# A change to a kernel

A Trainium2 kernel in raw Bass. Each change is traced through the code before it is run; then its result is given, and at the end why.

## The inputs

From the reference program:

~~~python
D_MODEL = 1024
BATCH = 1
SEQ = 128
DEPTH = 1
DEC_BATCH = 1
DEC_SEQ = 512
PAST_LEN = 256
GRID_W = 64
HEAD_DIM = 64
HEADS_A = 8
KV_HEADS_A = 2
GROUP_A = HEADS_A // KV_HEADS_A
HEADS_B = 4
VDIM_B = 2 * HEAD_DIM
WIDTH_A = HEADS_A * HEAD_DIM
WIDTH_B = HEADS_B * VDIM_B
N_EXPERTS = 16
EXPERT_DIM = 1024
CAPACITY_FACTOR = 2
Q_BLOCK = 128
ROPE_THETA = 10000.0
EPS = 1e-6
SPLIT_SIZES = (HEADS_A * HEAD_DIM, KV_HEADS_A * HEAD_DIM, KV_HEADS_A * HEAD_DIM,
               HEADS_B * 2 * HEAD_DIM, HEADS_B * 2 * HEAD_DIM, HEADS_B * VDIM_B,
               D_MODEL, D_MODEL)
IN_WIDTH = sum(SPLIT_SIZES)
kernel_name = 'hybrid_diffusion_gqa_diffattn_ecmoe_step'
~~~

The reference program's inputs, by name, type and shape:

~~~text
x_prompt: float32 [1, 128, 1024]
x_sample: float32 [1, 512, 1024]
cache_attn_k: float32 [1, 1, 256, 2, 64]
cache_attn_v: float32 [1, 1, 256, 2, 64]
cache_diff_k: float32 [1, 1, 256, 4, 2, 64]
cache_diff_v: float32 [1, 1, 256, 4, 128]
c: float32 [1, 1024]
c_ctx: float32 [1024]
w_mod: float32 [1, 1024, 6144]
b_mod: float32 [1, 6144]
g_attn_norm: float32 [1, 1024]
g_ffn_norm: float32 [1, 1024]
w_in: float32 [1, 1024, 4352]
g_q_norm: float32 [1, 64]
g_k_norm: float32 [1, 64]
lambda_q1: float32 [1, 4, 64]
lambda_k1: float32 [1, 4, 64]
lambda_q2: float32 [1, 4, 64]
lambda_k2: float32 [1, 4, 64]
g_diff_norm: float32 [1, 128]
w_branch_a: float32 [1, 512, 1024]
w_branch_b: float32 [1, 512, 1024]
w_out: float32 [1, 1024, 1024]
w_router: float32 [1, 1024, 16]
w_exp_gate: float32 [1, 16, 1024, 1024]
w_exp_up: float32 [1, 16, 1024, 1024]
w_exp_down: float32 [1, 16, 1024, 1024]
g_final: float32 [1024]
~~~

## The kernel

This version passes the check below. Parts that the changes do not touch are left out, as marked.

~~~python
from contextlib import ExitStack
import concourse.bass as bass
from concourse import mybir
F32 = mybir.dt.float32
F32R = mybir.dt.float32r
U32 = mybir.dt.uint32
ALU = mybir.AluOpType
ACT = mybir.ActivationFunctionType
AX = mybir.AxisListType
P = 128
D = 1024
KD = D // P
LAT, CTX = 512, 128
TOK = LAT + CTX
NT = TOK // P
NTL = LAT // P
PAST = 256
HD = 64
HA, KVA = 8, 2
HB = 4
MAPS = HA + 2 * HB
KMAPS = KVA + 2 * HB
KEYS = PAST + TOK
KT = KEYS // P
KTL = (PAST + LAT) // P
NE = 16
CAPL, CAPC = 2 * LAT // NE, 2 * CTX // NE
# ... lines 28 to 30 left out
NW = 512
CH = 2048
HALF = CH // 2
NRAW, NHL = 4, 6
ESLOT = 20
SETS = 3
# ... lines 37 to 39 left out
GEMMS = [("qa", 512, 8), ("qb", 512, 8), ("kv", 256, 8), ("kb", 512, 8), ("vb", 512, 8),
# ... lines 41 to 66 left out
def gemm_half(j, hh):
    return 2 * CHUNK["gemm", j, hh // 2] + hh % 2
# ... lines 69 to 71 left out
HALVES_B = gemm_half(5, 0)
SPLITS = [h for h in range(DENSE_HALVES) if STREAM[h // 2][0] == "gemm"]
SPLIT_OF = {h: n for n, h in enumerate(SPLITS)}
# ... lines 75 to 85 left out
MOD_COUNT = {e: 5 + n for n, e in enumerate(MOD_TURNS)}
# ... lines 87 to 97 left out
FIRST_CHUNK = {b: 4 * n for n, b in enumerate(EXPERT_BLOCKS)}
HEAD = [h for p in range(HA // 2) for h in (p, p + HA // 2)] + list(range(HA, MAPS))
# ... lines 100 to 141 stand in the diff
T_SELM, T_SELP = 1098, 1100
T_W = 1104
# ... lines 144 to 170 left out
def build(nc, x_prompt, x_sample, cache_attn_k, cache_attn_v, cache_diff_k, cache_diff_v, c, c_ctx,
# ... lines 172 to 175 left out
    ctx = ExitStack()
    with ctx:
        def sb(name, shape, dt=F32):
            return ctx.enter_context(nc.sbuf_tensor(name, shape, dt))
        def sem(name):
            return ctx.enter_context(nc.semaphore(name))
# ... lines 182 to 194 left out
        row_inv = sb("row_inv", [P, 8])
# ... lines 196 to 199 left out
        rows = sb("rows", [P, SETS, NE], U32)
# ... lines 201 to 205 left out
        def at(name, offset, shape, dt=F32):
            size = 4
            for n in shape[1:]:
                size *= n
            assert offset + size <= room, (name, offset + size, room)
            return nc.alloc_sbuf_tensor_at(name, shape, dt, offset=base + offset)
        NCH = len(STREAM)
        ident = tab[:, T_ID:T_ID + P]
# ... lines 214 to 216 left out
        one = tab[:, T_ONES:T_ONES + 1]
        RING = 151584
# ... lines 219 to 225 left out
        va_n = at("va_n", 76800, [P, KT, P])
        vb_n = at("vb_n", 83968, [P, KT, HB * P])
        x_n = at("x_n", 98304, [P, NT, D])
        q_n = at("q_n", 98304, [P, NT, MAPS, HD])
        T0 = 118784
# ... lines 231 to 238 left out
        k_n = at("k_n", T0 + 8192, [P, 2, KMAPS, 2, HD])
        k_ctx = at("k_ctx", T0 + 18432, [P, KMAPS, HD])
        vec = at("vec", T0 + 8192, [81, P])
        lam_w = at("lam_w", T0 + 8704, [P, 4, HB, HD])
# ... lines 243 to 256 stand in the diff
        yt_lo = at("yt_lo", 61440, [P, 8, TOK], F32R)
        mt_hi = at("mt_hi", 81920, [P, KD, TOK], F32R)
        mt_lo = at("mt_lo", 102400, [P, KD, TOK], F32R)
# ... lines 260 to 275 left out
        count = at("count", 5120, [NE, TOK])
# ... lines 277 to 298 left out
        early = [at(f"early{n}", o, [P, CH]) for n, o in enumerate((73728, 133120))]
# ... lines 300 to 314 left out
        y_lq = at("y_lq", 10240, [P, 2, 256])
        g_fin_q = at("g_fin_q", 12288, [P, 256])
# ... lines 317 to 322 stand in the diff
        x1_quarters = x1_dram.rearrange("t (q n) -> (t q) n", q=4)
        x2_quarters = x2_dram.rearrange("t g n -> (t g) n")
        ps = ctx.enter_context(nc.psum_tensor("ps", [P, 8 * 512], F32))
        def bank(b, lo=0, hi=512, rows=slice(None)):
            return ps[rows, 512 * b + lo:512 * b + hi]
# ... lines 328 to 335 left out
        s_ss = sem("s_ss"); s_rs = sem("s_rs"); s_xn = sem("s_xn"); s_xt = sem("s_xt")
        s_hth = sem("s_hth"); s_htl = sem("s_htl"); s_spill = sem("s_spill"); s_refill = sem("s_refill")
        s_acc = sem("s_acc"); s_free_d = sem("s_free_d"); s_free_a = sem("s_free_a")
        s_qsq = sem("s_qsq"); s_qss = sem("s_qss"); s_qrs = sem("s_qrs"); s_vah = sem("s_vah")
# ... lines 340 to 349 stand in the diff
        s_graw = [sem(f"s_graw{n}") for n in range(4)]; s_gacc = sem("s_gacc"); s_gate2 = sem("s_gate2")
        s_gb = sem("s_gb"); s_xr = sem("s_xr")
        s_x1 = sem("s_x1"); s_rawf = sem("s_rawf"); s_x1out = sem("s_x1out"); s_ss2 = sem("s_ss2"); s_rs2 = sem("s_rs2")
        s_xf = sem("s_xf"); s_x2t = sem("s_x2t"); s_x0 = sem("s_x0")
# ... lines 354 to 356 left out
        s_quarter = sem("s_quarter"); s_affp = sem("s_affp"); s_x2out = sem("s_x2out")
        s_xgd = [sem("s_xgd0"), sem("s_xgd1")]; s_xgt = sem("s_xgt"); s_xe = sem("s_xe"); s_xe0 = sem("s_xe0"); s_xt0 = sem("s_xt0"); s_xg0 = [sem(f"s_xg0{v}") for v in range(SETS)]
        s_silu2 = sem("s_silu2"); s_hm = sem("s_hm"); s_ht2 = sem("s_ht2")
        s_front = sem("s_front"); s_xl2 = sem("s_xrows"); s_last = sem("s_last"); s_lss = sem("s_lss")
# ... lines 361 to 367 stand in the diff
        def rope(eng, x, heads, t, tmp):
            cos = tab2[:, T_COS - T_KEPT + 64 * t:T_COS - T_KEPT + 64 * t + 64]
            sin = tab2[:, T_SIN - T_KEPT + 64 * t:T_SIN - T_KEPT + 64 * t + 64]
            n = heads * HD
# ... lines 372 to 382 left out
        for kind, j, q in STREAM:
# ... lines 384 to 390 left out
            name, n, kt = GEMMS[j]
            if name in W_IN_COL:
                per = CH // n
# ... lines 394 to 411 left out
        def raw_half(tensor, h):
            cols = slice((h % 2) * HALF, (h % 2 + 1) * HALF)
# ... lines 414 to 422 left out
        def split_hi(act, h):
            if h % 2 == 0:
                if h // 2 == FIRST:
                    act.wait_ge(s_rawf, 16)
                else:
                    act.wait_ge(s_raw[(h // 2) % NRAW], raw_count[h // 2])
            n = SPLIT_OF[h]
            if n >= NHL:
                act.wait_ge(s_half, SPLITS[n - NHL] + 1)
            act.activation(w_hi[:, n % NHL, :], raw_half(raw, h), ACT.Copy).then_inc(s_hi, 1)
        def split_lo(dve, h):
            n = SPLIT_OF[h]
            dve.wait_ge(s_hi, n + 1)
            dve.tensor_tensor(raw_half(raw_lo, h), raw_half(raw, h), w_hi[:, n % NHL, :].bitcast(F32), ALU.subtract)\
               .then_inc(s_lo, 1)
        def key_maps(group):
            kind, _, g = group
# ... lines 440 to 474 stand in the diff
            if t < NT - 1:
                eng.wait_ge(s_acc, (NT - 1) * j + t + 1)
            else:
                eng.wait_ge(s_half, gemm_half(j, halves_of(j) - 1) + 1)
# ... lines 479 to 492 left out
        def _(sp):
# ... lines 494 to 498 left out
            for n in LOADS:
                parts = chunks[n]
                if n == CHUNK["gemm", 14, 1]:
                    sp.wait_ge(s_half, gemm_half(11, 3) + 1)
# ... lines 503 to 526 stand in the diff
                    continue
                if n >= NRAW:
                    last_use = n - NRAW if n - NRAW != FIRST else n - 2 * NRAW
                    sp.wait_ge(s_half, 2 * last_use + 2)
                for rows, src in parts:
                    k = src.shape[1]
                    if STREAM[n][0] == "part":
                        dst = raw[rows, n % NRAW, :].rearrange("p (k s n) -> p k s n", k=k, s=2)
# ... lines 535 to 589 left out
            for t in range(NTL):
                sp.wait_ge(s_fy, t + 2)
                sp.dma_start(ys[t], x_f[:, t, :]).then_inc(s_yout, 16)
            sp.wait_ge(s_yout, 16 * NTL)
            sp.wait_ge(s_lout, 48)
            sp.wait_ge(s_out, 32)
        def expert_raw(c):
            return 16 * (c // ESLOT + 1)
        def paired_of(h):
            return h.rearrange("p (c j a) -> p c j a", j=2, a=32)
        def pairs_of(b):
            return b.rearrange("p (c a j) -> p c j a", j=2, a=32)
        @block.tensor
        def _(pe):
            def product(j, stat_hi, stat_lo, after_half=None, before_half=None, before_tile=None):
                nh = halves_of(j)
                _, n, kt = GEMMS[j]
                per = HALF // n
                for hh in range(0 if j else 3, nh):
                    h = gemm_half(j, hh)
                    if before_half and (j, hh) != (5, 0):
                        before_half(hh)
# ... lines 612 to 619 stand in the diff
                        after_half(0)
                        continue
                    for t in range(NT):
# ... lines 623 to 629 left out
                        for kk in range(per):
                            k = per * hh + kk
                            first, last = k == 0, k == kt - 1
# ... lines 633 to 739 left out
            def hth(k, tt):
                return ht[:, HT_HI[k], tt]
            def htl(k, tt):
                return ht[:, HT_LO[k], tt]
# ... lines 744 to 750 stand in the diff
                elif u == "ctx":
                    pe.wait_ge(s_free_a, 2 * NT)
                else:
# ... lines 754 to 760 stand in the diff
                    sources = [k_cache[:, x, :, :] for x in key_maps(group)]
                else:
                    sources = [k_n[:, u - 1, x, :, :] for x in key_maps(group)]
                for i, src in enumerate(sources):
                    mm = pe.transpose(bank(6 + n % 2, i * P, (i + 1) * P), src.rearrange("p a d -> p (a d)"), ident)
                mm.then_inc(s_ktr, 1)
# ... lines 767 to 793 left out
            first_step(3).then_inc(s_half, 4 // 2)
            first_step(4)
            first_step(5).then_inc(s_half, 1)
# ... lines 797 to 827 stand in the diff
                tt = slice(t * P, (t + 1) * P)
                if t < NTL:
                    for f in range(2):
                        rows = slice(HD * f, HD * f + HD)
                        mm = pe.matmul(bank(b + f, 0, KEY_PAIRS * P), q_t[rows, m % 4, tt], keys_t[rows, x, :],
                                       start=True, stop=True)
                else:
# ... lines 835 to 879 stand in the diff
                hi, lo = hi_half(h, NW)[:, k, :], lo_half(h, NW)[:, k, :]
                for t in tiles:
                    b, tt = bank(product_bank(5, t)), slice(t * P, (t + 1) * P)
                    pe.matmul(b, hth(k, tt), hi, start=(k == 0), stop=False)
# ... lines 884 to 933 stand in the diff
                  .then_inc(s_yms, 1)
# ... lines 935 to 962 left out
            for j in range(5, 15):
                name = GN[j]
                def before_tile(hh, t):
# ... lines 966 to 970 left out
                        turn(TURNS[j, hh, t])
# ... lines 972 to 978 stand in the diff
                    if j in (6, 8):
                        pe.wait_ge(s_yl, 4 if j == 6 else 8)
                    o = 0 if name[1] == "a" else 4
                    product(j, lambda k, tt: yt_hi[:, o + k, tt], lambda k, tt: yt_lo[:, o + k, tt],
# ... lines 983 to 1088 left out
        def _(act):
# ... lines 1090 to 1094 left out
            end_b = HALVES_B
# ... lines 1096 to 1119 left out
            act.dma_start(ht_dram.bitcast(F32), ht[:, 0:SPILLED, :].bitcast(F32)).then_inc(s_spill, 16)
            def key_copy(group):
# ... lines 1122 to 1127 stand in the diff
                    maps = key_maps(group)
                    dst = keys_t[:, maps[0]:maps[-1] + 1, u * P:(u + 1) * P]
                act.activation(dst, bank(6 + n % 2, 0, dst.shape[1] * P).rearrange("p (m c) -> p m c", c=P), ACT.Copy)\
                   .then_inc(s_kev, 1)
            def lead(j, stop, begin=0):
                for hh in range(begin, halves_of(j)):
                    h = gemm_half(j, hh) + 2
                    if h < stop:
                        split_hi(act, h)
# ... lines 1137 to 1160 left out
            lead(2, end_b)
            for t in range(NT):
                square_of(2, t, P)
# ... lines 1164 to 1178 stand in the diff
                    if hh == 3:
# ... lines 1180 to 1207 stand in the diff
                    dst = dst.rearrange("p (a b) -> p a b", a=2)
# ... lines 1209 to 1238 stand in the diff
                act.activation(y_sq[:, h % 2, :], y_t[:, 4 + h, :], ACT.Square).then_inc(s_ysq, 1)
            def mean_of_head(h):
# ... lines 1241 to 1377 left out
        def _(dve):
# ... lines 1379 to 1453 left out
            def lead(j, stop, begin=0):
                for hh in range(begin, halves_of(j)):
                    h = gemm_half(j, hh) + 2
                    if h < stop:
                        split_lo(dve, h)
# ... lines 1459 to 1522 left out
            dve.wait_ge(s_half, HALVES_B)
            def row_max(s):
                _, t = UNITS[s]
                dve.wait_ge(s_sc, s + 1)
                nm = neg_max[:, s % 8:s % 8 + 1]
                if t < NTL:
                    src = ps[:, 1024 * (s % 2):1024 * (s % 2) + 1024].rearrange("p (a b) -> p a b", a=2)
                    dve.tensor_reduce(nm, src[:, :, 0:384], AX.XY, ALU.max, negate=True).then_inc(s_max, 1)
                else:
                    dve.tensor_reduce(nm, bank(2 * (s % 2), 0, P), AX.X, ALU.max, negate=True).then_inc(s_max, 1)
            def inverse_sums(i):
# ... lines 1534 to 1572 stand in the diff
                dve.tensor_tensor(yt_lo[:, i, :], y_t[:, i, :], yt_hi[:, i, :].bitcast(F32), ALU.subtract)\
                   .then_inc(s_yl, 1)
# ... lines 1575 to 1609 left out
            def residual_of(j, t):
                cols = slice((j - 13) * NW, (j - 12) * NW)
# ... lines 1612 to 1879 left out
        def _(pool):
# ... lines 1881 to 1938 left out
                pool.sem_inc(s_kan, 1)
            pool.wait_ge(s_free_a, 2 * NT)
            pool.dma_start(new_attn_k[0, 0], k_ctx[:, 0:KVA, :]).then_inc(s_kout, 16)
            pool.dma_start(new_diff_k[0, 0].rearrange("p h i d -> p (h i d)"),
                           k_ctx[:, KVA:, :].rearrange("p m d -> p (m d)")).then_inc(s_kout, 16)
            pool.dma_start(new_attn_v[0, 0].rearrange("p h d -> p (h d)"), va_n[:, 2 + NTL, :]).then_inc(s_out, 16)
            pool.wait_ge(s_free_a, 3 * NT)
            pool.dma_start(new_diff_v[0, 0].rearrange("p h d -> p (h d)"), vb_n[:, 2 + NTL, :]).then_inc(s_out, 16)
            for i, (p, t) in enumerate(PUS):
                cols, o = KTL * P if t < NTL else P, 2 * i % 8
                a, b = prob_row(2 * i)[:, 0:cols], prob_row(2 * i + 1)[:, 0:cols]
                g = 2 * HB + p - PLAIN
                pool.wait_ge(s_inv, i + 1)
                if p < PLAIN:
# ... lines 1953 to 1960 stand in the diff
                pool.dma_start(gate1[:, v, :], b_mod[:, 2 * D:3 * D].to_broadcast([P, D])).then_inc(s_gb, 16)
            pool.wait_ge(s_half, gemm_half(12, 1) + 1)
# ... lines 1963 to 2057 left out
def kernel(**inputs):
# ... lines 2059 to 2064 left out
    for name in _INS:
        a = _np.ascontiguousarray(inputs[name])
        arrays[f"in_{name}_dram"] = a
        args.append(nc.dram_tensor(f"in_{name}_dram", a.shape, _mybir.dt.from_np(a.dtype), kind="ExternalInput").ap())
    a = table_of_constants()
    arrays["in_constants_dram"] = a
    args.append(nc.dram_tensor("in_constants_dram", a.shape, _mybir.dt.float32, kind="ExternalInput").ap())
    for i, shape in enumerate(_OUTS):
        args.append(nc.dram_tensor(f"out_{i}_dram", shape, _mybir.dt.float32, kind="ExternalOutput").ap())
# ... lines 2074 to 2076 left out
~~~

## The check

Each version is built for the chip and then run in the instruction-level simulator with its race detector on. The run must end, and the outputs must be finite and agree with the reference within bounds. A version can fail by a data race, a semaphore race, a deadlock, NaN or inf, wrong values, a read of memory that it has not written, or a refusal by the build. The simulator fills memory that was never written with NaN and refuses most reads of bytes that still belong to an earlier tile.

## Change 1, to the kernel above

~~~diff
--- before.py
+++ after.py
@@ -100,42 +100,27 @@
 PAIRS = MAPS // 2
 UNITS = [(2 * p + i, t) for p in range(PAIRS) for t in range(NT) for i in range(2)]
 U_LAST = {m: max(s for s, u in enumerate(UNITS) if u[0] == m) for m in range(MAPS)}
-LAG = 2
-PREP = {m: max(-1, NT * (m // 2) - 4 + m % 2) for m in range(MAPS)}
-QUERY_SLOTS = {PREP[m] for m in range(2, MAPS)}
 PUS = [(p, t) for p in range(PAIRS) for t in range(NT)]
 PLAIN = PAIRS - HB
-BLOCKS = [(p, b) for p in range(PAIRS) for b in range(3)]
-BLK_OF = {i: BLOCKS.index((p, min(t // 2, 2))) for i, (p, t) in enumerate(PUS)}
-BLK_END = {BLK_OF[i]: i for i in range(len(PUS))}
-SLOTS = len(PUS) + LAG + 3
-PIECES, Q_PIECES, P_PIECES = [], {}, {}
-for _i in range(-1, SLOTS):
-    for _m in range(MAPS):
-        if PREP[_m] == _i:
-            Q_PIECES[_m] = []
-            for _part in range(2):
-                Q_PIECES[_m].append(len(PIECES))
-                PIECES.append(("q", _m, _part))
-    if 0 <= _i - LAG < len(PUS):
-        _p, _t = PUS[_i - LAG]
-        P_PIECES[_i - LAG] = []
-        _tiles = range((KTL if _t < NTL else 1) * (2 if _p < PLAIN else 1))
-        for _o in range(0, len(_tiles), 4):
-            P_PIECES[_i - LAG].append(len(PIECES))
-            PIECES.append(("dve" if _o == 8 else "act", _i - LAG, _tiles[_o:_o + 4]))
+VALUE_PARTS = 3
+TURNED = []
+for _p, _t in PUS:
+    TURNED.append((TURNED[-1] if TURNED else 0) + (2 if _p < PLAIN else 1))
+KB, KBL = KEYS // 32, (PAST + LAT) // 32
 HT_HI = [2 * (KD - 1 - _k) for _k in range(KD)]
 HT_LO = [2 * (KD - 1 - _k) + 1 for _k in range(KD)]
-SPILLED = 3
-def pieces_before(kind, n):
-    return sum(1 for p in PIECES[:n + 1] if p[0] == kind)
+SPILLED = 10
 KEY_PAIRS = 3
 V_TILE = [0, 2, 3, 1, 4, 5]
-KEY_GROUPS = [("a", 0, 0), ("b", 0, 0), ("b", 0, 1), ("a", 1, 0), ("a", 2, 0), ("a", "ctx", 0), ("b", "ctx", 0),
-              ("b", 1, 0), ("b", 1, 1), ("b", 2, 0), ("b", 2, 1)]
+KEY_GROUPS = [("a", 0, 0), ("b", 0, 0), ("b", 0, 1), ("q", 0, 0), ("q", 1, 0), ("a", 1, 0), ("q", 2, 0), ("a", 2, 0),
+              ("q", 3, 0), ("q", 0, 1), ("a", "ctx", 0), ("q", 4, 0), ("q", 5, 0), ("q", 6, 0), ("q", 7, 0), ("q", 4, 1),
+              ("b", "ctx", 0), ("b", 1, 0), ("b", 1, 1), ("b", 2, 0), ("b", 2, 1)]
 KEY_AT = {_e: _n for _n, _e in enumerate(KEY_GROUPS)}
-KB_KEYS = {1: ("a", 1, 0), 2: ("a", 2, 0), 3: ("a", "ctx", 0)}
-VB_KEYS = {(2, 1): ("b", "ctx", 0), (2, 4): ("b", 1, 0), (3, 0): ("b", 1, 1), (3, 1): ("b", 2, 0), (3, 2): ("b", 2, 1)}
+Q_GROUPS = [_e for _e in KEY_GROUPS if _e[0] == "q"]
+KB_KEYS = {0: [("q", 0, 0), ("q", 1, 0)], 1: [("a", 1, 0), ("q", 2, 0)], 2: [("a", 2, 0), ("q", 3, 0)],
+           3: [("q", 0, 1), ("a", "ctx", 0)]}
+VB_KEYS = {(0, 0): ("q", 4, 0), (0, 3): ("q", 5, 0), (1, 1): ("q", 6, 0), (1, 3): ("q", 7, 0), (2, 0): ("q", 4, 1),
+           (2, 1): ("b", "ctx", 0), (2, 4): ("b", 1, 0), (3, 0): ("b", 1, 1), (3, 1): ("b", 2, 0), (3, 2): ("b", 2, 1)}
 T_ID, T_IOTA, T_SLAT, T_SCTX, T_EPS, T_NH, T_ONES = 0, 128, 192, 193, 194, 195, 196
 T_KEPT = 200
 T_SB, T_MEAN, T_COS, T_SIN = 202, 458, 586, 842
@@ -243,14 +228,13 @@
         k_raw = at("k_raw", T0 + 20992, [P, 2, KMAPS, HD])
         k_cache = at("k_cache", 71680, [P, KMAPS, 2, HD])
         tab2 = at("tab2", T0 + 29184, [P, T_W - T_KEPT])
-        probs = [at(f"probs{n}", o, [P, KTL * P]) for n, o in enumerate((0, 69120, 72192, 3072, T0 + 20992, T0 + 24064))]
+        probs = [at(f"probs{n}", 98304 + 3072 * n, [P, KTL * P]) for n in range(6)]
         q_t = at("q_t", 58880, [P, 4, TOK])
-        q_first = at("q_first", T0, [P, NT, 2, HD])
-        q_second = at("q_second", 80384, [P, NT, 2, HD])
+        q_stage = at("q_stage", 58880, [P, 4, LAT])
+        v_rep = [at("v_rep0", 69120, [P, KB, P]), at("v_rep1", 83968, [P, KB, P])]
+        p_t = [at("p_t0", RING + 8192, [P, 2, NTL, KBL, 32]), at("p_t1", 0, [P, 2, NTL, KBL, 32])]
+        p_ctx = at("p_ctx", T0 + 27136, [P, 2, 2, KB - KBL, 32])
         y_t = at("y_t", T0, [P, 8, TOK])
-        p_t = at("p_t", RING + 8192, [P, 2, 2 * KTL, 2 * P])
-        p_ctx = at("p_ctx", T0 + 27136, [P, 2, P])
-        q_third = at("q_third", T0 + 17920, [P, NT, 2, HD])
         y_sq = at("y_sq", 102400, [P, 2, TOK])
         y_rms = at("y_rms", 107520, [P, 2, TOK])
         yt_hi = at("yt_hi", 40960, [P, 8, TOK], F32R)
@@ -317,6 +301,8 @@
         quad_sum = at("quad_sum", 13312, [P, 4, 32])
         sq_lq = at("sq_lq", 13824, [P, 256])
         ht_dram = nc.dram_tensor("ht_dram", [P, SPILLED, TOK], F32R).ap()
+        q_dram = nc.dram_tensor("q_dram", [MAPS, HD, TOK], F32).ap()
+        v_dram = nc.dram_tensor("v_dram", [KEYS, 1 + HB, P], F32).ap()
         x1_dram = nc.dram_tensor("x1_dram", [TOK, D], F32).ap()
         x2_dram = nc.dram_tensor("x2_dram", [TOK + CAPC, 4, QROW], F32).ap()
         mods_dram = nc.dram_tensor("mods_dram", [D, 4], F32).ap()
@@ -340,10 +326,10 @@
         s_dve = sem("s_dve"); s_pool = sem("s_pool");
         s_qn = sem("s_qn"); s_kan = sem("s_kan"); s_ktr = sem("s_ktr"); s_kev = sem("s_kev")
         s_kc = sem("s_kc"); s_kpair = sem("s_kpair"); s_vc = sem("s_vc"); s_vac = sem("s_vac")
-        s_qt = sem("s_qt")
+        s_qt = sem("s_qt"); s_qst = sem("s_qst"); s_vst = sem("s_vst"); s_vrep = sem("s_vrep")
         s_sc = sem("s_sc"); s_max = sem("s_max"); s_exp = sem("s_exp");
         s_nrm = sem("s_nrm"); s_inv = sem("s_inv"); s_second = sem("s_second"); s_comb = sem("s_comb"); s_ptr = sem("s_ptr")
-        s_ph = sem("s_ph"); s_pl = sem("s_pl"); s_pv = sem("s_pv"); s_oev = sem("s_oev");
+        s_pv = sem("s_pv"); s_oev = sem("s_oev");
         s_ysq = sem("s_ysq"); s_yms = sem("s_yms"); s_yn = sem("s_yn")
         s_yh = sem("s_yh"); s_yl = sem("s_yl")
         s_mrg = sem("s_mrg"); s_mtr = sem("s_mtr"); s_mth = sem("s_mth"); s_mtl = sem("s_mtl")
@@ -361,7 +347,7 @@
         s_lrs = sem("s_lrs"); s_lout = sem("s_lout")
         s_fss = sem("s_fss"); s_frs = sem("s_frs"); s_fy = sem("s_fy")
         s_out = sem("s_out"); s_kout = sem("s_kout"); s_htf = sem("s_htf"); s_kn = sem("s_kn")
-        s_q2 = [sem("s_q2a"), sem("s_q2b")]; s_yme = sem("s_yme");
+        s_yme = sem("s_yme");
         block = ctx.enter_context(nc.Block())
         def gain(eng, x, heads, which):
             return eng.tensor_tensor(x, x, g_qk[:, which, :].unsqueeze(1).broadcast_to([P, heads, HD]), ALU.mult)
@@ -440,35 +426,20 @@
             return range(KVA) if kind == "a" else range(KVA + 4 * g, KVA + 4 * g + 4)
         def own_keys(t, a, b):
             return k_n[:, t % 2, a:b, t // 2, :] if t < NTL else k_ctx[:, a:b, :]
-        def two_of(m):
-            return q_second if m % 2 else q_third if m else q_first
         def key_map(m):
             return HEAD[m] // (HA // KVA) if m < HA else KVA + m - HA
         def prob_row(s):
             return probs[s % 6]
-        def turn_bank(n, cols):
-            return bank(4 + n % 3, 0, cols)
-        def prob_part(i, n):
-            _, t = PUS[i]
-            tiles = PIECES[n][2]
-            src = turn_bank(n, len(tiles) * P).rearrange("p (b c) -> p b c", c=P)
-            if t == NTL:
-                return p_ctx[:, 0:len(tiles), :], src
-            o = (t % 2) * P
-            return p_t[:, t // 2, tiles[0]:tiles[-1] + 1, o:o + P], src
-        def query_part(dst, m, part):
-            n = Q_PIECES[m][part]
-            cols = slice(0, LAT) if part == 0 else slice(LAT, TOK)
-            return dst[:, m % 4, cols], turn_bank(n, cols.stop - cols.start)
-        def prob_buffer_free(eng, s):
-            u = s - 6
-            i = u // 2
+        def wait_turned(eng, s):
+            i = s // 2
             if PUS[i][0] < PLAIN:
-                eng.wait_ge(s_ptr, P_PIECES[i][-1 if u % 2 else len(P_PIECES[i]) // 2] + 1)
-            elif u % 2:
-                eng.wait_ge(s_comb, i - PLAIN * NT + 1)
+                eng.wait_ge(s_ptr, TURNED[i] - 1 + s % 2)
             else:
-                eng.wait_ge(s_ptr, P_PIECES[i][-1] + 1)
+                eng.wait_ge(s_ptr, TURNED[i])
+        def values_of(p):
+            return (p + 1) % 2 if p >= PLAIN else 0
+        def values_loaded(p):
+            return 64 * (1 if p < PLAIN else p - PLAIN + 2)
         def product_bank(j, t):
             return (NT * j + t - (1 if j >= 5 else 0)) % NB6
         def wait_product(eng, j, t):
@@ -503,24 +474,52 @@
                     for q in range(4):
                         gate_chunk(q)
                 if n == HALVES_B // 2 + 3:
-                    for m in range(MAPS):
-                        if m == 0:
-                            sp.wait_ge(s_qn, NT)
-                            sp.wait_ge(s_qss, 2 * NT)
-                        elif m > 1:
-                            if m == 2:
-                                sp.wait_ge(s_half, HALVES_B)
-                                sp.wait_ge(s_kout, 32)
-                            sp.wait_ge(s_ptr, Q_PIECES[m - 2][-1] + 1)
-                        if m == HA:
-                            sp.wait_ge(s_qn, NT + NTL)
-                            sp.wait_ge(s_free_a, NT)
-                        for v in range(2):
-                            sp.dma_start(two_of(m)[:, :, v, :], q_n[:, :, HEAD[m], :]).then_inc(s_q2[m % 2], 16)
+                    def load_query(m):
+                        if m >= 4:
+                            sp.wait_ge(s_sc, U_LAST[m - 4] + 1)
+                        if m % 2 == 0 and m:
+                            sp.wait_ge(s_qt, 32 * m)
+                        for f in range(2):
+                            sp.dma_start(q_t[HD * f:HD * f + HD, m % 4, :], q_dram[HEAD[m]]).then_inc(s_qt, 16)
+                    def store_values(src, h):
+                        n = src.shape[2] // P
+                        for tile, at_tile, count in ((0, 0, 1), (1, 3, 1), (2, 1, 2), (4, 4, 3)):
+                            dst = v_dram[at_tile * P:(at_tile + count) * P, h:h + n, :]
+                            sp.dma_start(dst.rearrange("(t p) h n -> p t (h n)", p=P), src[:, tile:tile + count, :])\
+                              .then_inc(s_vst, 16)
+                    def load_values(p):
+                        h = 1 + p - PLAIN if p >= PLAIN else 0
+                        if p:
+                            sp.wait_ge(s_vrep, values_loaded(p) - 64)
+                        for a in range(4):
+                            sp.dma_start(v_rep[values_of(p)][32 * a:32 * a + 32, :, :],
+                                         v_dram[:, h, :].rearrange("(b c) n -> c b n", c=32)).then_inc(s_vrep, 16)
+                    sp.wait_ge(s_vah, NT)
+                    sp.wait_ge(s_vac, 16)
+                    store_values(va_n, 0)
+                    sp.wait_ge(s_qst, 16 * len(Q_GROUPS))
+                    for m in range(4):
+                        load_query(m)
+                    sp.wait_ge(s_vst, 64)
+                    sp.wait_ge(s_out, 16)
+                    sp.wait_ge(s_kev, 3)
+                    load_values(0)
+                    sp.wait_ge(s_free_a, 3 * NT)
+                    sp.wait_ge(s_vc, 16)
+                    store_values(vb_n, 1)
+                    sp.wait_ge(s_vst, 128)
+                    sp.wait_ge(s_out, 32)
+                    load_values(PLAIN)
+                    for p in range(2, PAIRS):
+                        load_query(2 * p)
+                        load_query(2 * p + 1)
+                        if PLAIN < p:
+                            sp.wait_ge(s_pv, p - 1)
+                            load_values(p)
                     sp.wait_ge(s_spill, 16)
-                    sp.wait_ge(s_ptr, len(PIECES))
+                    sp.wait_ge(s_pv, PAIRS - 1)
                     sp.dma_start(ht[:, 0:SPILLED, :].bitcast(F32), ht_dram.bitcast(F32)).then_inc(s_refill, 16)
-                    sp.wait_ge(s_pv, len(BLOCKS))
+                    sp.wait_ge(s_pv, PAIRS)
                 if n == FIRST:
                     (rows, src), = parts
                     sp.dma_start(raw_first.rearrange("p (k n) -> p k n", k=src.shape[1]), src).then_inc(s_rawf, 16)
@@ -612,8 +611,7 @@
                     pe.wait_ge(s_lo, SPLIT_OF[h] + 1)
                     hi, lo = hi_half(h, n), lo_half(h, n)
                     if (j, hh) == (5, 0):
-                        pe.wait_ge(s_ph, pieces_before("act", len(PIECES) - 1))
-                        pe.wait_ge(s_pl, pieces_before("dve", len(PIECES) - 1))
+                        pe.wait_ge(s_oev, PAIRS)
                         first_gates(0, (NT - 1,))
                         before_half(0)
                         first_gates(1, range(NT)).then_inc(s_half, 1)
@@ -744,7 +742,11 @@
             def turn_keys(group):
                 n = KEY_AT[group]
                 kind, u, g = group
-                if u == 0:
+                if kind == "q":
+                    pe.wait_ge(s_qn, NT if u < 4 else NT + NTL)
+                    if u >= 4 and g:
+                        pe.wait_ge(s_free_a, NT)
+                elif u == 0:
                     pe.wait_ge(s_kpair, 2)
                 elif kind == "a":
                     pe.wait_ge(s_kan, NT if u == "ctx" else u + 2)
@@ -754,7 +756,11 @@
                     pe.wait_ge(s_kn, u + 2)
                 if n >= 2:
                     pe.wait_ge(s_kev, n - 1)
-                if u == "ctx":
+                if kind == "q" and g:
+                    sources = [q_n[:, NTL, 2 * j:2 * j + 2, :] for j in range(u, u + 4)]
+                elif kind == "q":
+                    sources = [q_n[:, t, 2 * u:2 * u + 2, :] for t in range(NTL)]
+                elif u == "ctx":
                     maps = range(KVA) if kind == "a" else range(KVA, KMAPS)
                     sources = [k_ctx[:, x:x + 2, :] for x in maps[::2]]
                 elif u == 0:
@@ -797,31 +803,13 @@
             product(0, hth, htl, before_half=lambda hh: pe.wait_ge(s_htl, 2 * hh + 2))
             product(1, hth, htl, cached_keys)
             product(2, hth, htl)
-            product(3, hth, htl, lambda hh: turn_keys(KB_KEYS[hh]) if hh in KB_KEYS else None)
+            product(3, hth, htl, lambda hh: [turn_keys(group) for group in KB_KEYS[hh]])
             product(4, hth, htl, before_tile=lambda hh, t: turn_keys(VB_KEYS[hh, t]) if (hh, t) in VB_KEYS else None)
-            def piece_bank_free(n):
-                if n < 3:
-                    pe.wait_ge(s_kev, len(KEY_GROUPS))
-                elif PIECES[n - 3][0] == "act":
-                    pe.wait_ge(s_ph, pieces_before("act", n - 3))
-                elif PIECES[n - 3][0] == "dve":
-                    pe.wait_ge(s_pl, pieces_before("dve", n - 3))
-                else:
-                    pe.wait_ge(s_qt, pieces_before("q", n - 3))
-            def turn_queries(m):
-                pe.wait_ge(s_q2[m % 2], 32 * (m // 2 + 1))
-                for part in range(2):
-                    n = Q_PIECES[m][part]
-                    piece_bank_free(n)
-                    for v, t in enumerate(range(NTL) if part == 0 else (NTL,)):
-                        mm = pe.transpose(bank(4 + n % 3, v * P, (v + 1) * P),
-                                          two_of(m)[:, t, :, :].rearrange("p a d -> p (a d)"), ident)
-                    mm.then_inc(s_ptr, 1)
             def scores(s):
                 m, t = UNITS[s]
                 x = key_map(m)
-                if t in (0, NTL):
-                    pe.wait_ge(s_qt, pieces_before("q", Q_PIECES[m][t // NTL]))
+                if t == 0:
+                    pe.wait_ge(s_qt, 64 * (m // 2 + 1))
                 if s >= 2:
                     pe.wait_ge(s_exp, s - 1)
                 b = 2 * (s % 2)
@@ -835,45 +823,29 @@
                     rows = slice(HD * (x % 2), HD * (x % 2) + HD)
                     mm = pe.matmul(bank(b, 0, P), q_t[rows, m % 4, tt], keys_c[rows, x // 2, :], start=True, stop=True)
                 mm.then_inc(s_sc, 1)
-            def turn_probs(i, pieces):
-                for n in pieces:
-                    p, t = PUS[i]
-                    per = KTL if t < NTL else 1
-                    tiles = PIECES[n][2]
-                    if p >= PLAIN:
-                        pe.wait_ge(s_comb, i - PLAIN * NT + 1)
-                    else:
-                        pe.wait_ge(s_nrm, i + 1)
-                        if tiles[-1] >= per:
-                            pe.wait_ge(s_second, i + 1)
-                    piece_bank_free(n)
-                    for b, x in enumerate(tiles):
-                        kt = x % per
-                        mm = pe.transpose(bank(4 + n % 3, b * P, (b + 1) * P),
-                                          prob_row(2 * i + x // per)[:, kt * P:(kt + 1) * P], ident)
-                    mm.then_inc(s_ptr, 1)
-            def values(blk, kts):
-                p, b = BLOCKS[blk]
-                n = 2 * P if b < 2 else P
-                if kts[0] in (0, KTL):
-                    last = P_PIECES[BLK_END[blk]][-1]
-                    pe.wait_ge(s_ph, pieces_before("act", last))
-                    if pieces_before("dve", last):
-                        pe.wait_ge(s_pl, pieces_before("dve", last))
-                    if blk:
-                        pe.wait_ge(s_oev, blk)
-                for kt in kts:
-                    flags = {"start": kt in (0, KTL), "stop": kt in (KTL - 1, KTL)}
-                    if p < PLAIN:
-                        for v in range(2):
-                            rows = slice(v * HD, (v + 1) * HD)
-                            mm = pe.matmul(bank(7, 0, n, rows), va_n[:, V_TILE[kt] if kt < KTL else kt, rows],
-                                           p_t[:, b, v * KTL + kt, :] if b < 2 else p_ctx[:, v, :], **flags)
-                    else:
-                        h = p - PLAIN
-                        mm = pe.matmul(bank(7, 0, n), vb_n[:, V_TILE[kt] if kt < KTL else kt, h * P:(h + 1) * P],
-                                       p_t[:, b, kt, :] if b < 2 else p_ctx[:, 0, :], **flags)
-                if kts[-1] in (KTL - 1, KTL):
+            def values(p, part):
+                w, pt = v_rep[values_of(p)], p_t[(p + 1) % 2]
+                heads = 2 if p < PLAIN else 1
+                if part == 0:
+                    pe.wait_ge(s_vrep, values_loaded(p))
+                    pe.wait_ge(s_ptr, TURNED[NT * p + NTL - 1])
+                    if p:
+                        pe.wait_ge(s_oev, p)
+                n = KBL // VALUE_PARTS
+                for b in range(part * n, part * n + n):
+                    for a in range(4):
+                        for v in range(heads):
+                            rows, cols = slice(32 * a, 32 * a + 32), slice(P // heads * v, P // heads * (v + 1))
+                            mm = pe.matmul(bank(4 + a, 0, P, cols), w[rows, b, cols], pt[rows, v, :, b, :], start=(b == 0),
+                                           stop=(b == KBL - 1))
+                if part == VALUE_PARTS - 1:
+                    pe.wait_ge(s_ptr, TURNED[NT * p + NTL])
+                    for b in range(KBL, KB):
+                        for a in range(4):
+                            for v in range(heads):
+                                rows, cols = slice(32 * a, 32 * a + 32), slice(P // heads * v, P // heads * (v + 1))
+                                mm = pe.matmul(bank(4 + a, P, P + 32, cols), w[rows, b, cols], p_ctx[rows, (p + 1) % 2, v, b - KBL, :],
+                                               start=(b == KBL), stop=(b == KB - 1))
                     mm.then_inc(s_pv, 1)
             def first_gates(k, tiles):
                 h = gemm_half(5, 0)
@@ -884,50 +856,33 @@
                     pe.matmul(b, hth(k, tt), lo, start=False, stop=False)
                     mm = pe.matmul(b, htl(k, tt), hi, start=False, stop=False)
                 return mm
-            pe.wait_ge(s_vac, 16)
-            pe.wait_ge(s_vah, NT)
+            pe.wait_ge(s_kev, len(KEY_GROUPS))
             pe.wait_ge(s_free_a, 3 * NT - 1)
-            turn_queries(0)
-            turn_queries(1)
             scores(0)
             scores(1)
-            for i in range(SLOTS):
-                for m in range(2, MAPS):
-                    if PREP[m] == i:
-                        turn_queries(m)
-                if i == PLAIN * NT:
-                    pe.wait_ge(s_vc, 16)
-                    pe.wait_ge(s_free_a, 3 * NT)
-                pieces = P_PIECES[i - LAG] if 0 <= i - LAG < len(PUS) else []
-                early = 1 if i in QUERY_SLOTS else len(pieces)
-                turn_probs(i - LAG, pieces[:early])
-                if i < LAG:
+            for i in range(len(PUS)):
+                if i < 2:
                     for _ in range(2):
                         pe.matmul(bank(7, 0, KEY_PAIRS * P), q_t[:, 0, 0:P], keys_t[:, 0, :], start=True, stop=True)
+                if i == 2:
+                    pe.wait_ge(s_free_a, 3 * NT)
                 if i + 1 < len(PUS):
                     scores(2 * i + 2)
                     scores(2 * i + 3)
-                turn_probs(i - LAG, pieces[early:])
-                if i == len(PUS) - 1:
-                    pe.wait_ge(s_exp, len(UNITS))
-                    pe.wait_ge(s_lo, SPLIT_OF[gemm_half(5, 0)] + 1)
-                    first_gates(0, (0, 1))
-                elif i in (len(PUS), len(PUS) + 1):
-                    first_gates(0, (i - len(PUS) + 2,))
-                for blk, e in BLK_END.items():
-                    if BLOCKS[blk][1] < 2 and e + LAG + 1 == i:
-                        values(blk, (0, 1, 2))
-                    if BLOCKS[blk][1] < 2 and e + LAG + 2 == i:
-                        values(blk, (3, 4, 5))
-                    if BLOCKS[blk][1] == 2 and e + LAG + 2 == i:
-                        values(blk, (KTL,))
+                p, t = PUS[i]
+                if p and t < VALUE_PARTS:
+                    values(p - 1, t)
+            pe.wait_ge(s_exp, len(UNITS))
+            pe.wait_ge(s_lo, SPLIT_OF[gemm_half(5, 0)] + 1)
+            first_gates(0, range(NTL))
+            for part in range(VALUE_PARTS):
+                values(PAIRS - 1, part)
             def head_mean(h):
                 pe.wait_ge(s_ysq, h + 1)
                 if h:
                     pe.wait_ge(s_yme, 2 * h)
                 else:
-                    pe.wait_ge(s_oev, len(BLOCKS))
-                    pe.wait_ge(s_ph, pieces_before("act", len(PIECES) - 1))
+                    pe.wait_ge(s_oev, PAIRS)
                 mean = tab2[:, T_MEAN - T_KEPT:T_MEAN - T_KEPT + P]
                 pe.matmul(bank(6), mean, y_sq[:, h % 2, 0:512], start=True, stop=True)
                 pe.matmul(bank(7, 0, TOK - 512), mean, y_sq[:, h % 2, 512:TOK], start=True, stop=True)\
@@ -972,7 +927,7 @@
                     if j == 13 and hh == 2:
                         pe.wait_ge(s_mtl, NT + t + 1)
                 if j == 5:
-                    product(j, hth, htl, after_half=head_mean, before_half=lambda hh: pe.wait_ge(s_refill, 16) if hh == 3 else None)
+                    product(j, hth, htl, after_half=head_mean, before_half=lambda hh: pe.wait_ge(s_refill, 16) if hh == 1 else None)
                 elif name[0] == "g":
                     product(j, hth, htl, before_tile=before_tile)
                 elif name[0] == "w":
@@ -1122,6 +1077,19 @@
                 kind, u, g = group
                 n = KEY_AT[group]
                 act.wait_ge(s_ktr, n + 1)
+                if kind == "q":
+                    g4 = Q_GROUPS.index(group)
+                    act.activation(q_stage[:, g4 % 4, :], bank(6 + n % 2), ACT.Copy).then_inc(s_kev, 1)
+                    act.wait_ge(s_kev, n + 1)
+                    if g4:
+                        act.wait_ge(s_qst, 16 * g4)
+                    if g:
+                        dst = q_dram[2 * u:2 * u + 8, :, LAT:TOK].rearrange("(j m) d n -> (m d) j n", m=2)
+                        act.dma_start(dst, q_stage[:, g4 % 4, :].rearrange("p (j n) -> p j n", j=4)).then_inc(s_qst, 16)
+                    else:
+                        dst = q_dram[2 * u:2 * u + 2, :, 0:LAT].rearrange("m d n -> (m d) n")
+                        act.dma_start(dst, q_stage[:, g4 % 4, :]).then_inc(s_qst, 16)
+                    return
                 if u == "ctx":
                     dst = keys_c[:, 0:1, :] if kind == "a" else keys_c[:, 1:, :]
                 else:
@@ -1164,15 +1132,18 @@
                 act.activation(va_n[:, 2 + t, :], bank(product_bank(2, t), P, 2 * P), ACT.Copy).then_inc(s_vah, 1)
             for hh in range(4):
                 split_hi(act, gemm_half(3, hh) + 2)
-                if hh in KB_KEYS and hh < 3:
-                    key_copy(KB_KEYS[hh])
+                for group in KB_KEYS[hh][:1] if hh == 3 else KB_KEYS[hh]:
+                    key_copy(group)
             for t in range(NT):
                 wait_product(act, 3, t)
                 act.activation(own_keys(t, KVA, KMAPS), bank(product_bank(3, t)).rearrange("p (m c) -> p m c", c=HD),
                                ACT.Copy).then_inc(s_free_a, 1)
-            key_copy(KB_KEYS[3])
-            lead(4, end_b + 2)
-            for hh in (2, 3):
+            key_copy(KB_KEYS[3][1])
+            for hh in range(4):
+                if hh < 3:
+                    split_hi(act, gemm_half(4, hh) + 2)
+                if hh == 2:
+                    split_hi(act, gemm_half(4, 3) + 2)
                 for t in range(NT):
                     if (hh, t) in VB_KEYS:
                         key_copy(VB_KEYS[hh, t])
@@ -1180,28 +1151,11 @@
                         wait_product(act, 4, t)
                         act.activation(vb_n[:, 2 + t, :], bank(product_bank(4, t)), ACT.Copy).then_inc(s_free_a, 1)
             act.wait_ge(s_half, HALVES_B)
-            act.wait_ge(s_spill, 16)
-            def query_copy(m):
-                for part, n in enumerate(Q_PIECES[m]):
-                    act.wait_ge(s_ptr, n + 1)
-                    if m >= 4:
-                        act.wait_ge(s_sc, U_LAST[m - 4] + 1)
-                    dst, src = query_part(q_t, m, part)
-                    act.activation(dst, src, ACT.Copy).then_inc(s_qt, 1)
-            def probs_turned(i):
-                for n in P_PIECES[i]:
-                    if PIECES[n][0] != "act":
-                        continue
-                    act.wait_ge(s_ptr, n + 1)
-                    if BLK_OF[i] >= 3:
-                        act.wait_ge(s_pv, BLK_OF[i] - 2)
-                    dst, src = prob_part(i, n)
-                    act.activation(dst, src, ACT.Copy).then_inc(s_ph, 1)
             def exponent(s):
                 _, t = UNITS[s]
                 act.wait_ge(s_max, s + 1)
                 if s >= 6:
-                    prob_buffer_free(act, s)
+                    wait_turned(act, s - 6)
                 n = KTL * P if t < NTL else P
                 dst, src = prob_row(s)[:, 0:n], bank(2 * (s % 2), 0, n)
                 if t < NTL:
@@ -1209,30 +1163,23 @@
                     src = ps[:, 1024 * (s % 2):1024 * (s % 2) + 1024].rearrange("p (a b) -> p a b", a=2)[:, :, 0:384]
                 act.activation(dst, src, ACT.Exp, bias=neg_max[:, s % 8:s % 8 + 1],
                                accum_out=row_sum[:, s % 8:s % 8 + 1]).then_inc(s_exp, 1)
-            def output_block(blk):
-                p, b = BLOCKS[blk]
-                n = 2 * P if b < 2 else P
-                act.wait_ge(s_pv, blk + 1)
-                if blk == 0:
+            def output_block(p):
+                act.wait_ge(s_pv, p + 1)
+                if p == 0:
                     act.wait_ge(s_kout, 32)
-                act.activation(y_t[:, p, 2 * P * b:2 * P * b + n], bank(7, 0, n), ACT.Copy).then_inc(s_oev, 1)
-            query_copy(0)
-            query_copy(1)
-            for i in range(SLOTS):
-                if i < len(PUS):
-                    exponent(2 * i)
-                    exponent(2 * i + 1)
-                for blk, e in BLK_END.items():
-                    if e + LAG + 3 == i:
-                        output_block(blk)
-                for m in range(2, MAPS):
-                    if PREP[m] == i:
-                        query_copy(m)
-                if 0 <= i - LAG < len(PUS):
-                    probs_turned(i - LAG)
-            act.wait_ge(s_pv, len(BLOCKS))
+                four = ps[:, 4 * 512:].rearrange("p (a n) -> p a n", a=4)
+                act.activation(y_t[:, p, 0:LAT].rearrange("p (t a r) -> p a t r", a=4, r=32),
+                               four[:, :, 0:P].rearrange("p a (t r) -> p a t r", r=32), ACT.Copy)
+                act.activation(y_t[:, p, LAT:TOK].rearrange("p (a r) -> p a r", r=32), four[:, :, P:P + 32], ACT.Copy)\
+                   .then_inc(s_oev, 1)
+            for i, (p, t) in enumerate(PUS):
+                exponent(2 * i)
+                exponent(2 * i + 1)
+                if p and t == VALUE_PARTS:
+                    output_block(p - 1)
+            output_block(PAIRS - 1)
             split_hi(act, HALVES_B + 2)
-            act.wait_ge(s_oev, len(BLOCKS))
+            act.wait_ge(s_oev, PAIRS)
             def square_of_head(h):
                 if h >= 2:
                     act.wait_ge(s_yms, h - 1)
@@ -1534,39 +1481,41 @@
                 o = 2 * i % 8
                 dve.wait_ge(s_exp, 2 * i + 2)
                 dve.reciprocal(row_inv[:, o:o + 2], row_sum[:, o:o + 2]).then_inc(s_inv, 1)
-            def combine(i):
+            def turn_probs(s):
+                i, v = s // 2, s % 2
                 p, t = PUS[i]
-                cols, o = KTL * P if t < NTL else P, 2 * i % 8
-                a, b = prob_row(2 * i)[:, 0:cols], prob_row(2 * i + 1)[:, 0:cols]
                 if p >= PLAIN:
+                    if v:
+                        return
+                    dve.wait_ge(s_comb, i - PLAIN * NT + 1)
+                elif v:
                     dve.wait_ge(s_second, i + 1)
-                    dve.scalar_tensor_tensor(a, a, row_inv[:, o:o + 1], b, ALU.mult, ALU.subtract).then_inc(s_comb, 1)
-            def probs_turned(i):
-                for n in P_PIECES[i]:
-                    if PIECES[n][0] != "dve":
-                        continue
-                    dve.wait_ge(s_ptr, n + 1)
-                    if BLK_OF[i] >= 3:
-                        dve.wait_ge(s_pv, BLK_OF[i] - 2)
-                    dst, src = prob_part(i, n)
-                    dve.tensor_copy(dst, src).then_inc(s_pl, 1)
+                else:
+                    dve.wait_ge(s_nrm, i + 1)
+                if p >= 2:
+                    dve.wait_ge(s_pv, p - 1)
+                if t < NTL:
+                    dst, n = p_t[(p + 1) % 2][:, v, t, :, :], KTL * P
+                else:
+                    dst, n = p_ctx[:, (p + 1) % 2, v, :, :], P
+                dve.transpose(dst.rearrange("p b r -> p (b r)"), prob_row(s)[:, 0:n]).then_inc(s_ptr, 1)
+            dve.wait_ge(s_spill, 16)
             row_max(0)
             row_max(1)
-            for i in range(SLOTS):
-                if 1 <= i <= len(PUS):
-                    inverse_sums(i - 1)
-                if 0 <= i - LAG < len(PUS) and i not in QUERY_SLOTS:
-                    probs_turned(i - LAG)
+            for i in range(len(PUS)):
                 if i + 1 < len(PUS):
                     row_max(2 * i + 2)
-                if 1 <= i <= len(PUS):
-                    combine(i - 1)
+                inverse_sums(i)
+                if i:
+                    turn_probs(2 * i - 2)
                 if i + 1 < len(PUS):
                     row_max(2 * i + 3)
-                if 0 <= i - LAG < len(PUS) and i in QUERY_SLOTS:
-                    probs_turned(i - LAG)
+                if i:
+                    turn_probs(2 * i - 1)
+            turn_probs(len(UNITS) - 2)
+            turn_probs(len(UNITS) - 1)
             dve.wait_ge(s_out, 32)
-            dve.wait_ge(s_pv, len(BLOCKS))
+            dve.wait_ge(s_pv, PAIRS)
             split_lo(dve, HALVES_B + 2)
             def head_lo(i):
                 dve.wait_ge(s_yh, i + 1)
@@ -1953,8 +1902,12 @@
                     pool.tensor_scalar(a, a, row_inv[:, o:o + 1], one, ALU.mult, ALU.mult).then_inc(s_nrm, 1)
                     pool.tensor_scalar(b, b, row_inv[:, o + 1:o + 2], one, ALU.mult, ALU.mult).then_inc(s_second, 1)
                 else:
+                    pool.tensor_scalar(a, a, row_inv[:, o:o + 1], one, ALU.mult, ALU.mult).then_inc(s_nrm, 1)
                     pool.tensor_scalar(b, b, row_inv[:, o + 1:o + 2], lam[:, g:g + 1], ALU.mult, ALU.mult)\
                         .then_inc(s_second, 1)
+                    pool.wait_ge(s_nrm, i + 1)
+                    pool.wait_ge(s_second, i + 1)
+                    pool.tensor_tensor(a, a, b, ALU.subtract).then_inc(s_comb, 1)
             pool.wait_ge(s_kout, 32)
             pool.wait_ge(s_half, gemm_half(11, 3) + 1)
             for v in range(2):
~~~

### Trace

1. Hunks in order.
- Constants: PIECES and BLOCKS go; TURNED, KB=28, KBL=24, SPILLED=10 and ten "q" key groups arrive.
- Buffers: probs at 98304+3072n, q_stage at 58880, v_rep at 69120 and 83968, p_t0 at RING+8192, p_t1 at 0, p_ctx doubled; DRAM q_dram and v_dram.
- Semaphores: s_qst, s_vst, s_vrep are new; s_ph, s_pl, s_q2 go.
- SP: load_query, store_values, load_values, and refill after s_pv.
- PE: "q" groups through banks 6/7; `values` in 32-row tiles to banks 4 to 7; the start of the score loop.
- ACT: "q" copies and stores, reordered splits, output_block; query_copy and its s_qt increments go.
- DVE: turn_probs by 32x32 transpose. Pool: s_nrm in every unit, and the subtraction.

2. Does p_t1 trample live ht? It is 2·4·24·32·4 = 24576 bytes at 0. Ten spilled slots of TOK·4 = 2560 bytes make 25600. DVE has `dve.wait_ge(s_spill, 16)` after s_half HALVES_B. The refill waits for s_pv 7, when p=6, the last user of p_t1, is read out; p=7 uses p_t0. HT_HI[3]=8 and HT_LO[3]=9 are spilled, and half 1 of product 5 holds k=2,3, so the refill wait at `hh == 1` is the right one. Closed, if ht starts at 0, which is left out.

3. Does the transposed multiply compute the right sum? The vector-engine skill page says the DVE transposes independent 32×32 blocks. So p_t[32a+c, v, t, b, r] holds row 32a+r, key 32b+c. v_rep row 32a+c, block b holds key 32b+c. Each quadrant a sums over b into bank 4+a, and output_block places it as (t a r). The store order (0→0, 1→3, 2,3→1,2, 4..6) matches V_TILE. The second group at columns 128 to 159 starts after the first has stopped, so clearing the bank's bits harms no open sum. The four row tiles go to four banks. Values closed.

4. Prob and p_t reuse: TURNED for p=0 is 2,4,6,8,10. exponent(6) waits for s_ptr TURNED[0]-1 = 1, exponent(7) for 2. At p=4 both halves wait for the single transpose. For p>=2 DVE waits for s_pv p-1, so pair p-2 is consumed. values(0) runs at i=5,6,7 and output_block(0) on ACT at i=8; values(1) at i=10 waits for s_oev 1. No cycle there.

5. q_stage and q_t share 58880. SP waits for s_qst 160, all ten stores, before load_query(0). Slot reuse: at group g4-1, ACT waited for stores 0 to g4-2, so g4-4 is done. s_qt: the SP waits for 64 before m=2 and 128 before m=4, so PE's 64(m//2+1) counts whole pairs. Closed.

6. v_rep0 spans 69120 to 83456 over k_cache and va_n. load_values(0) waits for s_kev 3, s_vst 64 and s_out 16. On Pool, the new_attn_v store and, after s_free_a 3·NT, the new_diff_v store both add 16 to s_out, with no wait for the first between them. Can 16 come from a mixture? The DMA skill page says that two DMAs in flight on one semaphore can let the wait pass before the first has landed. Nothing printed makes the second issue follow SP's wait. This stays open as a possible semaphore race; in ordinary timing the first store is finished long before the second starts.

7. The start of scores. The PE lines are now `pe.wait_ge(s_kev, len(KEY_GROUPS))`, `pe.wait_ge(s_free_a, 3 * NT - 1)`, then `scores(0)`.
Which banks hold product 4? product_bank(4,t) = (20+t) % NB6. NB6's line is left out; products 3 and 4 run while key turns use banks 6 and 7, which fits six. Then t=0..4 lie in banks 2, 3, 4, 5, 0. So tile 4 of vb sits in bank 0.

8. Who orders the ACT copy of tile 4 before scores(0)? ACT in the hh=3 turn does, per t, key_copy for t=0,1,2, then wait_product and `act.activation(vb_n[:, 2 + t, :], ...).then_inc(s_free_a, 1)`. s_free_a reaches 14 after t=3 and 15 after t=4. PE waits for 14, so tile 4 may be unread. s_kev 21 is raised at t=2, earlier still.

9. Could s_qt supply the order? In the old code s_qt came from query_copy on ACT, placed after all five vb copies and `act.wait_ge(s_half, HALVES_B)`; ACT's queue is strict FIFO, so waiting for it covered tile 4. The new s_qt comes from SP's load_query, which follows s_qst 160. The last q group, ("q",4,1), is copied at (2,0), before any vb copy. In the new block, SP's waits before load_query(0) are s_vah, s_vac and s_qst, none raised by the tile 4 copy. The `s_free_a 3*NT` wait on PE is at i == 2, after scores(0) to scores(5).

10. Is the overlap real in time? PE ends product 4, ACT copies t=3 and raises 14, then starts on bank 0 for t=4. PE, freed by 14, issues scores(0) with start=True into bank 0. The q loads have roughly the last two halves of product 4 to arrive, so s_qt 64 can be met by then. The PSUM skill page says that a TensorE write and a ScalarE read of one bank and quadrant collide with no arbitration. The suspicion stands.

11. Other places. first_gates(0, range(NTL)) uses banks 0 to 3 after all exponents; tile 4 in bank 4 waits for s_oev PAIRS, as does head_mean in 6/7. Pool's in-place subtraction waits for its own s_nrm and s_second. What lay at 58880 and 69120 earlier is left out.

12. Weighing. Step 8 gives an unordered PE write and ACT read of bank 0, met at the first score, before the second s_out store of step 6 can even be issued (it needs s_free_a 15). A data race is therefore the expected first failure, with the s_out wait as the runner-up.

Verdict before the run: it fails with a data race (chance of passing: 7 in 100).

### Result

The version failed with a data race.

~~~text
PsumBankConflict: PSUM bank conflict (core 0): Activation READ(ps) and the earlier PE WRITE(ps) both use PSUM bank 0, partitions 0-31, and nothing orders them: the earlier instruction is PE instruction #785 and engine Activation is only synchronized with PE instructions through #784.
Prior Instruction I-1708 :  PE Matmult wait:S[s_qt]>=64 out=[dt.float32@ps_set:[[4096, 128], [1, 384]]] in=[dt.float32@keys_t_53_set:[[3840, 64], [1, 384]], dt.float32@q_t_82_set:[[2560, 64], [1, 128]]] start_tensor_calc=True stop_tensor_calc=True tile_size=(64, 128) tile_position=(0, 0) 
Current Instruction I-10052 : ACT Activation wait:S[s_half]>=34 out=[dt.float32@vb_n_57_set+3072:[[3584, 128], [1, 512]]] in=[dt.float32@ps_set:[[4096, 128], [1, 512]], 0, 1, 0] func=ActivationFunctionType.Copy  update:S[s_free_a]++1
~~~

## Trying a fix

Steps 7 to 10 found it: I-1708 is scores(0) writing bank 0 on `s_qt` 64; I-10052 is the tile 4 copy into vb_n. PE must wait for `s_free_a` 15, not 14. Step 6's uncounted `s_out` increment also needs its order from Pool.

~~~diff
--- before.py
+++ after.py
@@ -858,5 +858,5 @@
                 return mm
             pe.wait_ge(s_kev, len(KEY_GROUPS))
-            pe.wait_ge(s_free_a, 3 * NT - 1)
+            pe.wait_ge(s_free_a, 3 * NT)
             scores(0)
             scores(1)
@@ -1893,4 +1893,5 @@
             pool.dma_start(new_attn_v[0, 0].rearrange("p h d -> p (h d)"), va_n[:, 2 + NTL, :]).then_inc(s_out, 16)
             pool.wait_ge(s_free_a, 3 * NT)
+            pool.wait_ge(s_out, 16)
             pool.dma_start(new_diff_v[0, 0].rearrange("p h d -> p (h d)"), vb_n[:, 2 + NTL, :]).then_inc(s_out, 16)
             for i, (p, t) in enumerate(PUS):
~~~

Count 15 comes only after the last vb copy, so scores(0) follows every read of product 4. ACT needs nothing from the scores for that copy, so no cycle forms; the wait at `i == 2` becomes redundant. Pool's new wait puts the second store after the increments that SP's wait counts, and the first store depends on nothing later. Overlaps of the new buffers with left-out ones, and wrong values there, remain the main risk. Chance of passing: 77 in 100.

The patched version passed the check.

The run confirms that the two waits together pass; the patched version was not run on a chip. The first wait cures the bank 0 race by ordering all of ACT's product 4 copies before the first score. The first matmul of `scores(0)` writes bank 0, the bank that tile 4's copy reads, so the wait asks for no more order there than that bank needs. The `s_out` wait was not tested alone, so the run does not prove that it was needed.

## Why change 1 failed

The deciding rule, from the Trainium skill's PSUM page, is that two engines' accesses to one bank and quadrant must be ordered, whatever their addresses.

Before the change ACT itself raised `s_qt` in `query_copy`, after all five vb copies. PE's wait for it therefore covered the copy that its `s_free_a` wait, one short, left out. A chip could be harmed: a collision there, or values overwritten before they are copied (not run).

For `s_out` the rule is that an increment which a wait did not count has to be ordered after the wait or after the increments that it counted. Before the change the printed waits on `s_out` asked for the full 32, so neither store could stand in for the other.

The trace in hindsight. The forecast was right. Steps 7 to 9 decided it and hold: tile 4 lies in bank (20 + 4) % 6 = 0, `scores(0)` starts at bank 2 × (0 % 2) = 0, `s_free_a` at 14 after t = 3, and `s_qt` no longer raised after tile 4's copy. Step 7 inferred six for `NB6`, whose line is left out; the message's bank 0 fits it. Step 10's arrival time was an estimate, and the message shows that PE's write came first. Where `ht` starts, in step 2, remains left out. The runner-up, `s_out` at 16 with two stores able to count, was not reached by the failing run. The patched version orders the second store after the first, so whether the check would have reported it stays unshown.

To carry over. When the producer of a semaphore moves to another engine, list everything the old producer had done before raising it. Then check each PSUM bank the waiter writes against the exact count of the release semaphore that remains.
